# A change to a kernel

A Trainium2 kernel in raw Bass. Each change is traced through the code before it is run; then its result is given, and at the end why.

## The inputs

From the reference program:

~~~python
D_MODEL = 1024
BATCH = 1
SEQ = 128
DEPTH = 2
DEC_BATCH = 1
DEC_SEQ = 512
PAST_LEN = 128
GRID_W = 64
HEAD_DIM = 64
NA_HEADS = 8
NA_WIN_R = 8
NA_WIN_C = 16
GQA_HEADS = 8
GQA_KV_HEADS = 2
BRANCH_W = 512
N_BRANCH = 4
CONV_K = 3
POOL_WINDOWS = (2, 4, 8, 16)
POOL_GROUPS = 4
POOL_GW = BRANCH_W // POOL_GROUPS
N_EXPERTS = 16
EXPERT_FF = 1024
EC_CAPACITY = 2
Q_BLOCK = 128
ROPE_THETA = 10000.0
LN_EPS = 1e-6
RMS_EPS = 1e-6
N_MOD = 6
ADA_INIT = 0.5
DEEPNORM_ALPHA = (2 * DEPTH) ** 0.25
DEEPNORM_BETA = (8 * DEPTH) ** -0.25
NA_W = NA_HEADS * HEAD_DIM
GQA_QW = GQA_HEADS * HEAD_DIM
GQA_KW = GQA_KV_HEADS * HEAD_DIM
IN_SIZES = (NA_W, NA_W, NA_W, GQA_QW, GQA_KW, GQA_KW, BRANCH_W, BRANCH_W, BRANCH_W, BRANCH_W, N_BRANCH * D_MODEL)
IN_OFFSETS = tuple(int(v) for v in np.cumsum(IN_SIZES)[:-1])
IN_W = int(sum(IN_SIZES))
kernel_name = "hybrid_diffusion_gated_branch_trunk_step"
~~~

The reference program's inputs, by name, type and shape:

~~~text
x_prompt: float32 [1, 128, 1024]
x_sample: float32 [1, 512, 1024]
cache_na_k: float32 [1, 2, 128, 8, 64]
cache_na_v: float32 [1, 2, 128, 8, 64]
cache_gqa_k: float32 [1, 2, 128, 2, 64]
cache_gqa_v: float32 [1, 2, 128, 2, 64]
c: float32 [1, 1024]
c_ctx: float32 [1024]
w_ada: float32 [2, 1024, 6144]
b_ada: float32 [2, 6144]
w_in: float32 [2, 1024, 8448]
na_rpb: float32 [2, 8, 15, 31]
qn_g: float32 [2, 64]
kn_g: float32 [2, 64]
conv_w: float32 [2, 3, 512]
conv_b: float32 [2, 512]
pool_w: float32 [2, 4, 128, 128]
pool_scale: float32 [2, 512]
w_branch: float32 [2, 4, 512, 1024]
w_out: float32 [2, 1024, 1024]
ln1_g: float32 [2, 1024]
ln1_b: float32 [2, 1024]
ln2_g: float32 [2, 1024]
ln2_b: float32 [2, 1024]
w_router: float32 [2, 1024, 16]
w_gate: float32 [2, 16, 1024, 1024]
w_up: float32 [2, 16, 1024, 1024]
w_down: float32 [2, 16, 1024, 1024]
~~~

## The kernel

This version passes the check below. Parts that the changes do not touch are left out, as marked.

~~~python
from contextlib import ExitStack
import numpy as np
import concourse.bass as bass
from concourse import mybir
F32 = mybir.dt.float32
F32R = mybir.dt.float32r
BF16 = mybir.dt.bfloat16
U32 = mybir.dt.uint32
ALU = mybir.AluOpType
ACT = mybir.ActivationFunctionType
AX = mybir.AxisListType
P = 128
BANK = 512
D = 1024
DK = D // P
DEPTH = 2
LAT, CTX, PAST = 512, 128, 128
TOK = LAT + CTX
NT = TOK // P
NLT = LAT // P
HT = TOK // 2
GW = 64
GR = LAT // GW
HD = 64
NH = 8
# ... lines 26 to 29 left out
NE = 16
FF = 1024
FK = FF // P
CAP_L = 2 * LAT // NE
CAP_C = 2 * CTX // NE
CAP = CAP_L + CAP_C
# ... lines 36 to 44 left out
BIAS_W = KC + QC
# ... lines 46 to 51 left out
SLOT = DK * BANK
# ... lines 53 to 58 left out
SLOTS += [("wo", 0), ("wo", 1)]
# ... lines 60 to 66 left out
def slot_of(key):
    s = SLOTS.index(key)
# ... lines 69 to 74 left out
PRODUCT_NO = {key: n for n, key in enumerate(PRODUCTS)}
# ... lines 76 to 79 left out
def slot_key(key):
    kind, g = key
# ... lines 82 to 91 left out
def build_program(nc, x_sample, x_prompt, cna_k, cna_v, cg_k, cg_v, cond, small, w_ada, w_main, w_gkv,
# ... lines 93 to 95 left out
    with ExitStack() as ctx:
# ... lines 97 to 114 left out
        rope = sb("rope", [P, NLT, 2, HD])
        corr = sb("corr", [P, 4, 16])
        gate_cols = sb("gate_cols", [P, 32])[:, :]
        eps = sb("eps", [P, 1])
# ... lines 119 to 121 left out
        router = sb("router", [P, DK, NE])
# ... lines 123 to 129 left out
        mv = sb("mv", [P, 2, NT, 2])
        std = sb("std", [P, 2, NT])
        rstd = sb("rstd", [P, 2, NT])
        lg = sb("lg", [P, NT, 4 + NE])
        aff = sb("aff", [P, NT, NE])
        rsum = aff[:, :, :].rearrange("p a b -> p (a b)")[:, 0:NATT]
        vals = sb("vals", [NE, CAP])
        idx_u = sb("idx_u", [NE, CAP], U32)
        idx_f = sb("idx_f", [NE, CAP])
        idx_t = sb("idx_t", [CAP, NE + 1], U32)
        g_t = sb("g_t", [CAP, NE + 1])
        idx_cur = sb("idx_cur", [CAP, 2], U32)
        g_cur = sb("g_cur", [CAP, 2])
        class Carve:
            def __init__(self, arena, size):
                self.arena, self.size, self.at = arena, size, 0
            def take(self, *dims):
                n = int(np.prod(dims))
                a = self.arena[:, self.at:self.at + n]
                self.at += n
                assert self.at <= self.size, (self.at, self.size)
# ... lines 151 to 157 left out
        bias_at = c.at
        bias = c.take(NH, GR, BIAS_W)
        vwin_at = c.at
# ... lines 161 to 173 left out
        merged = c.take(DK, TOK)
        sg = c.take(2, TOK)
        prod = c.take(2, TOK)
        br_high_at = c.at
        c.take(BK, TOK)
        br_high = shared_r[:, br_high_at:c.at].rearrange("p (a b) -> p a b", a=BK)
        lnb = shared[:, c.at:c.at + D]
        L_high_at = c.at
# ... lines 182 to 184 left out
        affT = sg.rearrange("p a b -> p (a b)")[0:NE, 0:TOK]
# ... lines 186 to 193 left out
        hid_at = m.at
# ... lines 195 to 209 left out
        adarow = work[0:2, 0:2 * BANK].rearrange("p (a b) -> p a b", a=2)
# ... lines 211 to 216 left out
        vstage = br[:, 3].rearrange("p a b -> p (a b)")[:, 0:NLT * BW].rearrange("p (t n) -> p t n", t=NLT)
# ... lines 218 to 220 left out
        x1 = brf[:, 2048:4096].rearrange("p (a b) -> p a b", a=2)
        xa = brf[:, 4096:6144].rearrange("p (a b) -> p a b", a=2)
# ... lines 223 to 231 left out
        acc = [ctx.enter_context(nc.psum_tensor(f"acc{i}", [P, 2, BANK], F32)) for i in range(4)]
        accf = [a[:, :, :].rearrange("p a b -> p (a b)") for a in acc]
# ... lines 234 to 236 left out
        x1_scr = nc.dram_tensor("x1_scr", [TOK, D], F32, kind="Internal").ap()
        y_acc = nc.dram_tensor("y_acc", [TOK, D], F32, kind="Internal").ap()
        def out_rows(t):
            return y_sample[0, t * P:(t + 1) * P, :] if t < NLT else y_prompt[0, :, :]
# ... lines 241 to 255 left out
        x1_out = [sem(f"x1_out{i}") for i in range(2)]
# ... lines 257 to 327 left out
        y_full = sem("y_full")
        z_free = sem("z_free")
        var_ready = sem("var_ready")
        std1_ready = sem("std1_ready")
        x1_ready = sem("x1_ready")
        xa_ready = sem("xa_ready")
        x1T_full = sem("x1T_full")
        xmT_ready = sem("xmT_ready")
        r_full = sem("r_full")
        negl_ready = sem("negl_ready")
        el_ready = sem("el_ready")
        aff_ready = sem("aff_ready")
        affT_full = sem("affT_full")
        affT_copied = sem("affT_copied")
# ... lines 342 to 369 left out
        def unit(key, semaphore, count):
            freed_by[key] = (semaphore, count)
            plan.append(key)
# ... lines 373 to 396 left out
                unit(("g", t), g_copied, 2 * t + 2)
            for n in STEP_PRODUCTS[t]:
                kind, f = PROJ[n]
                unit(PROJ[n], pool_copied if kind == "pool" else c_copied, f + 1)
            if t >= 1:
                unit(("gt", t - 1), gt_copied, 2 * (t - 1) + 2)
        unit(("gc",), gc_copied, 1)
        for f in range(BK):
            unit(("ch", f), u_ready, f + 1)
            unit(("mix", f), mix_copied, f + 1)
        for f in range(BK):
            unit(("cb", f), conv_ready, f + 1)
        AFTER_ATT = len(plan)
        for g in range(4 * DK):
            unit(("L", g), sig_ready, g + 1)
            unit(("B", g), prod_done, g + 1)
        for t in range(NT + 3):
            if t < NT:
                unit(("y", t), z_free, t + 1)
            if 2 <= t < NT + 2:
                unit(("r", t - 2), el_ready, t - 1)
            if t >= 3:
                unit(("affT", t - 3), affT_copied, t - 2)
            if 1 <= t < NT + 1:
                unit(("x1T", t - 1), xmT_ready, DK * t)
        unit(("sel",), sel_ready, 2)
# ... lines 423 to 428 stand in the diff
            return users[-1] if users else None
        def pair(key):
            return place[at[key]]
        def scores_at(a):
            return accf[(a % 4) // 2][:, (a % 2) * BANK:] if a < NA_UNITS else accf[a % 2]
        def turned_at(a):
            return acc[2][:, a % 2, :] if a < NA_UNITS else accf[2]
        def out_at(block):
            return acc[3][:, block % 2, :]
        def turned_free(a):
            return (pt_copied_act, a + 1) if a < NA_UNITS else (pt_copied_dve, a - NA_UNITS + 1)
        def halves(key):
            return acc[pair(key)][:, :, 0:HT]
        def by_half(a):
            return a.rearrange("p (a b) -> p a b", a=2)
        def released(key):
            kind, n = key
            if kind == "ada":
                return ada_done, n + 1
            if kind == "wo":
                return y_full, NT
            if kind == "gkv":
                return g_full, NT
            return product_done, max(PRODUCT_NO[p] for p in PRODUCTS if slot_key(p) == key) + 1
        def done(n):
            return product_done, n + 1
        def weight_tile(n):
# ... lines 456 to 458 left out
            width = 2 * P if kind == "gkv" else BANK
# ... lines 460 to 478 left out
        def value_tile(a, j):
# ... lines 480 to 484 left out
            tile = NT - 1 if b == NB else j if j < NLT else NT
            return gv[:, tile, g * HD:(g + 1) * HD]
        def bias_of(h, b):
            last = bias[:, h, GR - 1, BIAS_W - 1 - BIAS_AT[b]:BIAS_W - BIAS_AT[b]]
            return bc(last, (-BIAS_W, GR), (-1, KC))
        def group_cols(g):
            return slice(0, LAT) if g == 0 else slice(LAT, TOK)
        with nc.Block() as block:
# ... lines 493 to 502 left out
            def _(dve):
                nc.vector.memset(eps[:], EPS).then_inc(const_ready, 1)
# ... lines 505 to 508 left out
        with nc.Fori(0, DEPTH) as layer:
            with nc.Block() as block:
                @block.sync
                def _(sp):
                    src = {"ada": lambda i: w_ada[layer, i], "gkv": lambda i: w_gkv[layer],
                           "gate": lambda i: w_gate_in[layer, i], "wb": lambda i: w_branch[layer, i],
                           "wo": lambda i: w_out[layer, i]}
# ... lines 516 to 519 left out
                    for n, key in enumerate(SLOTS):
                        r, use = slot_of(key)
                        a = src[key[0]](key[1])
# ... lines 523 to 525 left out
                        if key == ("cb", 0):
                            sp.wait_ge(g_full, NT)
                            for row in range(GR):
                                for rr in range(GR):
                                    a = bias_rows[layer]
                                    sp.dma_start(bias[row:P:GR, :, rr, :],
                                                 bass.AP(a.tensor, a.offset + (row + rr) * 64,
                                                         [[1, QC], [15 * 64, NH], [1, BIAS_W]])).then_inc(bias_in, 16)
                        if n == 0:
                            sp.dma_start(xstage[:, 0:NLT, :], y_sample[0].rearrange("(t p) n -> p t n", p=P))\
                                .then_inc(x_in, 16)
                            sp.dma_start(xstage[:, NLT, :], y_prompt[0]).then_inc(x_in, 16)
# ... lines 538 to 547 left out
                    for n in range(EXP_RING):
                        if n < RING:
                            sp.wait_ge(*released([key for key in SLOTS if slot_of(key)[0] == n][-1]))
# ... lines 551 to 559 left out
                    last = NE // EXPERTS_IN_BODY - 1
# ... lines 561 to 566 left out
                def _(pe):
                    def acquire(key):
                        n = last_user(at[key])
                        if n is not None:
                            pe.wait_ge(*freed_by[plan[n]])
                        return accf[pair(key)]
                    def arrived(key):
                        r, use = slot_of(key)
# ... lines 575 to 579 left out
                    def product(key, rhs, groups=((0, HT), (BANK, HT))):
                        n = PRODUCT_NO[key]
                        pe.wait_ge(w_ready, n + 1)
                        out = acquire(key)
# ... lines 584 to 610 left out
                    for i in range(ADA_SLOTS):
                        w = arrived(("ada", i))
                        out = acquire(("ada", i))
                        for k in range(DK):
                            mm = nc.tensor.matmul(out[0:2, 0:BANK], cvec[:, k, :], w[:, k * BANK:(k + 1) * BANK],
# ... lines 616 to 768 left out
                            product(("L", 0), h_cols)
                        if a >= 0:
                            values(a)
                        if a % NH == 1 and a > NH:
                            turn_block(a // NH - 1)
                    turn_block(NBLK - 1)
                    def branch_cols(n):
                        def rhs(k, i):
                            high, low = br_high[:, k, :], br_r[:, n, k, :]
                            if n == 0:
                                if i == 0:
                                    return tuple(a[:, 0:LAT].rearrange("p (b i r) -> p r b i", b=NB, i=QC)
                                                 for a in (high, low))
                                return high[:, LAT:TOK], low[:, LAT:TOK]
                            return high[:, i * HT:(i + 1) * HT], low[:, i * HT:(i + 1) * HT]
                        return rhs
                    pe.wait_ge(ot_copied, NBLK)
                    pe.wait_ge(*turned_free(NATT - 1))
                    for g in range(4 * DK):
                        n = merge_unit(g)[0]
                        if g:
                            product(("L", g), h_cols)
                        pe.wait_ge(br_ready, BK * (n + 1))
                        if n == 0:
                            product(("B", g), branch_cols(n), ((0, LAT), (LAT, CTX)))
                        else:
                            product(("B", g), branch_cols(n))
# ... lines 796 to 810 stand in the diff
                            for k in range(DK):
                                mm = nc.tensor.matmul(out[:, 0:NE], xmT[:, t % 2, k, :], router[:, k, :],
                                                      start=(k == 0), stop=(k == DK - 1))
                            mm.then_inc(r_full, 1)
                        if t >= 3:
                            pe.wait_ge(aff_ready, t - 2)
                            out = acquire(("affT", t - 3))
                            nc.tensor.transpose(out[0:NE, 0:P], aff[:, t - 3, :], ident[:]).then_inc(affT_full, 1)
                        if 1 <= t < NT + 1:
                            pe.wait_ge(x1_ready, t)
                            out = acquire(("x1T", t - 1))
                            for k in range(DK):
# ... lines 823 to 828 stand in the diff
                    nc.tensor.transpose(out[0:CAP, NE:2 * NE], vals[:, :], ident[0:NE, 0:NE]).then_inc(sel_full, 1)
                    def split_block(i, n):
                        pe.wait_ge(exp_ready, splits(i, n))
                        return exp_high[n % HIGHS], exp_slot_r[n % EXP_RING]
                    def three(out, x_high, x_low, w_high, w_low, start, stop):
                        nc.tensor.matmul(out, x_high, w_high, start=start, stop=False)
                        nc.tensor.matmul(out, x_high, w_low, start=False, stop=False)
                        return nc.tensor.matmul(out, x_low, w_high, start=False, stop=stop)
                    def half_product(i, j, part, pair_no, half):
                        w_high, w_low = split_block(i, PER_EXPERT * j + part)
                        for k in range(DK):
                            rows, cols = slice(k * CAP, (k + 1) * CAP), slice(k * BANK, (k + 1) * BANK)
                            mm = three(acc[pair_no][0:CAP, half, :], xs_high[:, j, rows], xsT_r[:, j, rows],
                                       w_high[:, cols], w_low[:, cols], k == 0, k == DK - 1)
                        mm.then_inc(part_done[part], 1)
                    def down_product(i, j, half):
                        n = PER_EXPERT * j + 4 + half
                        if half == 0:
                            w_high, w_low = split_block(i, n)
                        else:
                            pe.wait_ge(exp_full[n % EXP_RING], arrivals(i, n))
                            w = exp_slot[n % EXP_RING]
                        for c in range(2):
                            for k in range(4):
                                rows = slice(k * CAP, (k + 1) * CAP)
                                cols = slice(k * D + c * BANK, k * D + (c + 1) * BANK)
                                out = acc[2][0:CAP, c, :]
# ... lines 856 to 861 left out
                    def turn_hidden(half):
                        for k in range(4):
                            mm = nc.tensor.transpose(acc[3][:, 0, k * CAP:(k + 1) * CAP],
                                                     hdn[:, half * BANK + k * P:half * BANK + (k + 1) * P],
# ... lines 866 to 874 left out
                    pe.wait_ge(gather_done, layer * (16 * (NE + 1)) + 16)
# ... lines 876 to 878 left out
                    with pe.Fori(0, NE // EXPERTS_IN_BODY) as i:
                        for j in range(EXPERTS_IN_BODY):
# ... lines 881 to 893 left out
                            pe.wait_ge(gather_done, layer * (16 * (NE + 1)) + i * (16 * EXPERTS_IN_BODY) + 16 * (j + 2))
# ... lines 895 to 906 left out
                def _(act):
# ... lines 908 to 925 left out
                    for i in range(ADA_SLOTS):
# ... lines 927 to 929 left out
                        nc.scalar.activation(adarow[:, i % 2, :], accf[pair(("ada", i))][0:2, 0:BANK], copy)\
                            .then_inc(ada_copied, 1)
                        if i == 0:
                            for t in range(NT):
                                act.wait_ge(xt_full, t + 1)
                                nc.scalar.activation(hT[:, :, t * P:(t + 1) * P],
                                                     accf[pair(("xt", t))].rearrange("p (k n) -> p k n", k=DK), copy)\
# ... lines 937 to 944 left out
                    for f in range(BK):
                        high_ahead_of(PRODUCT_NO["q", f])
                        a = acc[pair(("q", f))]
# ... lines 948 to 957 left out
                    nc.scalar.activation(grow[:], accf[pair(("gateT",))][0:32, 0:P], copy).then_inc(gateT_copied, 1)
# ... lines 959 to 963 left out
                    for f in range(BK):
                        high_ahead_of(PRODUCT_NO["v", f])
                        nc.scalar.activation(by_half(vT[:, f, :]), halves(("v", f)), copy).then_inc(vraw_copied, 1)
                        if f == 0:
                            act.wait_ge(kc_full, 1)
                            nc.scalar.activation(na_kT[:, :, TOK:TOK + PAST],
                                                 accf[pair(("kc",))][:, 0:BW].rearrange("p (f n) -> p f n", f=BK), copy)\
                                .then_inc(kc_copied, 1)
                            act.wait_ge(ks_full, 1)
                            nc.scalar.activation(k_state, accf[pair(("ks",))][:, 0:BW], copy).then_inc(ks_copied, 1)
# ... lines 974 to 979 left out
                    for t in range(NT):
                        act.wait_ge(v_full, t + 1)
                        nc.scalar.activation(vstage[:, t, :] if t < NLT else vctx, accf[pair(("vt", t))][:, 0:BW], copy)\
# ... lines 983 to 993 left out
                    for t in range(NT + 1):
                        if t < NT:
                            act.wait_ge(g_full, t + 1)
                            a = accf[pair(("g", t))]
# ... lines 998 to 1002 left out
                            nc.scalar.activation(qk_std[:, t, :], qk_ss[:, t, :], ACT.Sqrt, bias=eps[:, 0:1],
# ... lines 1004 to 1011 left out
                        if t >= 1:
                            act.wait_ge(gt_full, t)
                            a = accf[pair(("gt", t - 1))]
# ... lines 1015 to 1026 left out
                    nc.scalar.activation(gkT[:, :, TOK:TOK + PAST],
                                         accf[pair(("gc",))][:, 0:2 * P].rearrange("p (f n) -> p f n", f=KVH), copy)\
                        .then_inc(gc_copied, 1)
                    act.wait_ge(small_in, 16)
                    for f in range(4):
                        high_weights(PRODUCT_NO["ch", f] + 1)
                        act.wait_ge(mix_full, f + 1)
                        nc.scalar.activation(br[:, 3, f, :], accf[pair(("mix", f))][:, 0:TOK], copy,
                                             scale=smallp[:, 64 + f:65 + f]).then_inc(mix_copied, 1)
                    def load_windows(first):
                        for b in range(first, first + 2):
                            for half in range(2):
                                rows = v_scr.rearrange("(r c) n -> r c n", c=GW)[4 * half:4 * half + 4,
                                                                               KEY_COL[b]:KEY_COL[b] + KC, :]
                                act.dma_start(vwin[:, 2 * b + half, :], rows).then_inc(vwin_in[first // 2], 16)
# ... lines 1042 to 1048 left out
                    def exps(a):
# ... lines 1050 to 1053 left out
                        nc.scalar.activation(probs[:, a % 3, 0:n], scores_at(a)[:, 0:n], ACT.Exp,
                                             bias=negmax[:, a:a + 1], accum_out=sums[:, a:a + 1])\
# ... lines 1056 to 1090 left out
                    def load_ln(n, dst, signal):
                        a = ln_p[layer, n]
                        act.dma_start(dst, bass.AP(a.tensor, a.offset, [[0, P], [1, D]])).then_inc(signal, 16)
                    for g in range(2):
                        act.dma_start(gate1[:, g, :].rearrange("p (k n) -> p k n", k=DK),
                                      bass.AP(gate_scr.tensor, gate_scr.offset + g * P, [[0, P], [2 * P, DK], [1, P]]))\
                            .then_inc(gate1_in, 16)
                    for g in range(4 * DK):
                        if g + 1 < 4 * DK:
                            high_weights(PRODUCT_NO["L", g + 1])
                            high_weights(PRODUCT_NO["B", g + 1])
                        if g and g % DK == 0:
                            act.wait_ge(*done(PRODUCT_NO["B", g - 1]))
                            high_branch(g // DK)
                        act.wait_ge(*done(PRODUCT_NO["L", g]))
                        if g >= 2:
                            act.wait_ge(prod_done, g - 1)
                        nc.scalar.activation(by_half(sg[:, g % 2, :]), halves(("L", g)), ACT.Sigmoid)\
                            .then_inc(sig_ready, 1)
                    def load_x(t):
                        if t >= 2:
                            act.wait_ge(z_free, t - 1)
                        act.dma_start(xin[:, t % 2, :], out_rows(t)).then_inc(xin_in[t % 2], 16)
                    act.wait_ge(prod_done, 4 * DK)
                    act.wait_ge(merged_add, 3 * DK)
                    load_ln(0, lng, ln1_in)
                    load_ln(1, lnb, ln1_in)
# ... lines 1118 to 1133 stand in the diff
                                                 bias=lg[:, t - 2, 1:2], accum_out=lg[:, t - 2, 2:3])\
                                .then_inc(el_ready, 1)
                        if 1 <= t < NT + 1:
                            act.wait_ge(x1T_full, t)
                            if t >= 3:
                                act.wait_ge(r_full, t - 2)
                            g = 0 if t - 1 < NLT else 1
                            for k in range(DK):
                                nc.scalar.activation(xmT[:, (t - 1) % 2, k, :],
# ... lines 1143 to 1148 stand in the diff
                    load_ln(2, lng, ln2_in)
                    load_ln(3, lnb, ln2_in)
                    act.wait_ge(y_full, NT)
                    for g, lo, hi in ((0, 0, CAP_L), (1, CAP_L, CAP)):
                        act.dma_start(gate2[lo:hi, :].rearrange("p (k n) -> p k n", k=DK),
                                      bass.AP(gate_scr.tensor, gate_scr.offset + (16 + g) * P,
                                              [[0, hi - lo], [2 * P, DK], [1, P]])).then_inc(gate2_in, 16)
                    def high_block(i, n, first=False):
                        act.wait_ge(exp_full[n % EXP_RING], arrivals(i, n))
                        if not first:
                            act.wait_ge(*multiplied(i, n - HIGHS))
                        nc.scalar.activation(exp_high[n % HIGHS], exp_slot[n % EXP_RING], copy).then_inc(exp_high_ready, 1)
                    act.wait_ge(*done(len(PRODUCTS) - 1))
                    for p in range(2):
                        act.wait_ge(x1_out[p], 32 * ((NT + 1 - p) // 2))
                    high_block(0, 0, first=True)
                    high_block(0, 1, first=True)
                    def experts_act(i, last):
                        for j in range(EXPERTS_IN_BODY):
                            e1 = i * EXPERTS_IN_BODY + (j + 1)
                            e2 = i * (2 * EXPERTS_IN_BODY) + 2 * (j + 1)
                            n = PER_EXPERT * j
                            def silu(half):
                                cols = slice(half * BANK, (half + 1) * BANK)
                                act.wait_ge((gate0_done, gate1_done)[half], e1)
                                act.wait_ge(hidden_ready, e2 - 1 + half)
                                nc.scalar.activation(act_s[:, cols], acc[0][0:CAP, half, :], ACT.Silu)\
# ... lines 1176 to 1192 left out
                    with act.Fori(0, NE // EXPERTS_IN_BODY - 1) as i:
                        experts_act(i, False)
                    experts_act(NE // EXPERTS_IN_BODY - 1, True)
                    act.wait_ge(scatter_done, layer * (16 * NE) + 16 * NE)
                    for t in range(2):
                        act.dma_start(xin[:, t % 2, :], y_acc[t * P:(t + 1) * P, :]).then_inc(zin_in[t % 2], 16)
                    for t in range(NT):
                        act.wait_ge(var2_ready, t + 1)
                        nc.scalar.activation(std[:, 1, t:t + 1], mv[:, 1, t, 1:2], ACT.Sqrt, bias=eps[:, 0:1])\
                            .then_inc(std2_ready, 1)
                        act.wait_ge(x2_ready, t + 1)
                        act.dma_start(out_rows(t), x1[:, t % 2, :]).then_inc(x2_out[t % 2], 16)
                        if t + 2 < NT:
                            act.dma_start(xin[:, t % 2, :], y_acc[(t + 2) * P:(t + 3) * P, :]).then_inc(zin_in[t % 2], 16)
# ... lines 1207 to 1209 left out
                def _(dve):
                    v = nc.vector
                    chained = [0]
                    def link(ins):
                        chained[0] += 1
                        ins.then_inc(dve_step, 1)
                        dve.wait_ge(dve_step, chained[0])
# ... lines 1217 to 1226 left out
                    link(modulation(0, 16, o_bank))
                    link(v.tensor_scalar(mod[:, :, 8:16], mod[:, :, 8:16], 1.0, None, ALU.add))
                    dve.wait_ge(xt_copied, NT)
                    for k in range(DK):
                        for g in range(2):
                            x = hT[:, k, group_cols(g)]
                            v.tensor_scalar(x, x, mod[:, g, 8 + k:9 + k], mod[:, g, k:k + 1], ALU.mult, ALU.add)\
# ... lines 1234 to 1253 left out
                    for t in range(NT):
                        x = gtok[:, t % 2, 0:640]
                        dve.wait_ge(g_copied, 2 * t + 2)
                        link(v.tensor_tensor(t1, x, x, ALU.mult))
                        v.tensor_reduce(qk_ss[:, t, :], t1.rearrange("p (h d) -> p h d", d=HD), AX.X, ALU.add)\
                            .then_inc(ss_ready, 1)
                        dve.wait_ge(std_ready, t + 1)
                        link(v.reciprocal(qk_rstd[:, t, :], qk_std[:, t, :]))
                        xh = x.rearrange("p (h d) -> p h d", d=HD)
                        link(v.tensor_tensor(xh, xh, bc(qk_rstd[:, t, :], (1, 10), (0, HD)), ALU.mult))
                        link(v.tensor_tensor(xh[:, 0:NH, :], xh[:, 0:NH, :], bc(gain[:, 0, :], (0, NH), (1, HD)), ALU.mult))
                        link(v.tensor_tensor(xh[:, NH:10, :], xh[:, NH:10, :], bc(gain[:, 1, :], (0, KVH), (1, HD)), ALU.mult))
                        if t < NLT:
                            link(v.tensor_tensor(t1.rearrange("p (h d) -> p h d", d=HD), xh,
                                                 bc(rope[:, t, 0, :], (0, 10), (1, HD)), ALU.mult))
                            link(v.tensor_tensor(t2.rearrange("p (h d) -> p h d", d=HD), xh,
                                                 bc(rope[:, t, 1, :], (0, 10), (1, HD)), ALU.mult))
                            x4, c4, s4 = (z.rearrange("p (h q n) -> p h q n", h=20, q=2) for z in (x, t1, t2))
                            link(v.tensor_tensor(x4[:, :, 0, :], c4[:, :, 0, :], s4[:, :, 1, :], ALU.subtract))
                            link(v.tensor_tensor(x4[:, :, 1, :], s4[:, :, 0, :], c4[:, :, 1, :], ALU.add))
# ... lines 1274 to 1283 left out
                    for i in range(3):
                        link(v.memset(pu[i], 0.0))
                    def pooling(f, win):
# ... lines 1287 to 1290 left out
                        link(v.tensor_copy(u[:, 8:8 + LAT], br[:, 3, f, 0:LAT]))
                        link(v.tensor_copy(u[:, 24 + LAT:24 + TOK], br[:, 3, f, LAT:TOK]))
                        link(v.tensor_tensor(wa[:, 1:PW], u[:, 0:PW - 1], u[:, 1:PW], ALU.add))
                        cur, other, step, lo = wa, wb, 1, 1
                        while 2 * step < win:
                            lo += step
                            link(v.tensor_tensor(other[:, lo:PW - lo + 1], cur[:, lo - step:PW - lo + 1 - step],
                                                 cur[:, lo + step:PW - lo + 1 + step], ALU.add))
                            cur, other, step = other, cur, 2 * step
                        for at0, n in ((8, LAT), (24 + LAT, CTX)):
                            e = bc(cur[:, at0:at0 + 1], (n - 8, 2), (1, 8))
                            link(v.tensor_tensor(e, e, corr[:, f, :].rearrange("p (a b) -> p a b", a=2), ALU.mult))
                        for at0, n, o in ((8, LAT, 0), (24 + LAT, CTX, LAT)):
                            ins = v.scalar_tensor_tensor(out=br[:, 3, f, o:o + n], in0=cur[:, at0:at0 + n],
                                                         scalar=1.0 / win, in1=u[:, at0:at0 + n],
                                                         op0=ALU.mult, op1=ALU.subtract)
                            if o == 0:
                                link(ins)
                        ins.then_inc(pool_ready, 1)
                    for f, win in enumerate(POOL_WINDOWS):
# ... lines 1311 to 1315 left out
                        v.tensor_tensor(u, halves(("ch", f)), u, ALU.mult).then_inc(u_ready, 1)
                    def conv_product(f):
                        dve.wait_ge(*done(PRODUCT_NO["cb", f]))
                        v.tensor_tensor(by_half(br[:, 2, f, :]), halves(("cb", f)), by_half(conv_y), ALU.mult)\
                            .then_inc(conv_ready, 1)
                    dve.wait_ge(pool_ready, 4)
                    for f in range(BK):
# ... lines 1323 to 1329 left out
                        link(v.tensor_scalar(conv_y, u, tap[1], smallp[:, 60 + f:61 + f], ALU.mult, ALU.add))
                        for lo, hi in ((0, LAT), (LAT, TOK)):
                            link(v.scalar_tensor_tensor(out=conv_y[:, lo + 1:hi], in0=u[:, lo:hi - 1], scalar=tap[0],
                                                        in1=conv_y[:, lo + 1:hi], op0=ALU.mult, op1=ALU.add))
                            link(v.scalar_tensor_tensor(out=conv_y[:, lo:hi - 1], in0=u[:, lo + 1:hi], scalar=tap[2],
                                                        in1=conv_y[:, lo:hi - 1], op0=ALU.mult, op1=ALU.add))
                        if f < BK - 1:
                            conv_product(f)
                    def maxima(a):
# ... lines 1339 to 1342 left out
                        if kind == "na" and b < NB:
# ... lines 1344 to 1346 left out
                            link(v.tensor_tensor(win, win, bias_of(h, b), ALU.add))
                        v.reduce_max(negmax[:, a:a + 1], out[:, 0:n], AX.X, negate=True).then_inc(rowmax_ready, 1)
                    def block_norm(j):
                        dve.wait_ge(pv_done, NH * (j + 1))
                        link(v.reciprocal(rsum[:, NH * j:NH * (j + 1)], sums[:, NH * j:NH * (j + 1)]))
                        if j >= 2:
                            dve.wait_ge(ot_full, j - 1)
                        v.tensor_tensor(otok[:, j % 2, :].rearrange("p (h d) -> p h d", d=HD),
                                        out_at(j).rearrange("p (h d) -> p h d", d=HD),
                                        bc(rsum[:, NH * j:NH * (j + 1)], (1, NH), (0, HD)), ALU.mult)\
# ... lines 1357 to 1381 left out
                    for g in range(4 * DK):
                        if g + 1 < 4 * DK:
                            low_weights(PRODUCT_NO["L", g + 1])
                            low_weights(PRODUCT_NO["B", g + 1])
                        n, _, d = merge_unit(g)
                        if g and g % DK == 0:
                            low_branch(n)
                        a = accf[pair(("B", g))][:, 0:TOK] if n == 0 else halves(("B", g))
                        gates = sg[:, g % 2, :] if n == 0 else by_half(sg[:, g % 2, :])
                        dve.wait_ge(sig_ready, g + 1)
                        dve.wait_ge(*done(PRODUCT_NO["B", g]))
                        if n == 0:
                            v.tensor_tensor(merged[:, d, :], a, gates, ALU.mult).then_inc(prod_done, 1)
                            continue
                        if added:
                            dve.wait_ge(merged_add, added)
                        added += 1
                        v.tensor_tensor(by_half(prod[:, g % 2, :]), a, gates, ALU.mult).then_inc(prod_done, 1)
                        dve.wait_ge(prod_done, g + 1)
                        v.tensor_tensor(merged[:, d, :], merged[:, d, :], prod[:, g % 2, :], ALU.add)\
                            .then_inc(merged_add, 1)
                    def layer_norm(n, t, z, out, var_ready, std_ready, got):
                        for j in range(2):
                            link(v.bn_stats(stats[:, n, t, 6 * j:6 * j + 6], z[:, j * BANK:(j + 1) * BANK]))
                        v.bn_aggr(mv[:, n, t, :], stats[:, n, t, :]).then_inc(var_ready, 1)
                        dve.wait_ge(std_ready, t + 1)
                        link(v.reciprocal(rstd[:, n, t:t + 1], std[:, n, t:t + 1]))
                        link(v.tensor_scalar(z, z, mv[:, n, t, 0:1], rstd[:, n, t:t + 1], ALU.subtract, ALU.mult))
                        link(v.tensor_tensor(z, z, lng, ALU.mult))
# ... lines 1411 to 1417 stand in the diff
                            dve.wait_ge(y_full, t + 1)
                            link(v.tensor_tensor(z, accf[pair(("y", t))], gate1[:, g, :], ALU.mult))
                            dve.wait_ge(xin_in[t % 2], 16 * (t // 2 + 1))
                            v.scalar_tensor_tensor(out=z, in0=xin[:, t % 2, :], scalar=ALPHA, in1=z,
                                                   op0=ALU.mult, op1=ALU.add).then_inc(z_free, 1)
                            dve.wait_ge(z_free, t + 1)
                            if t >= 2:
                                dve.wait_ge(x1T_full, t - 1)
                                dve.wait_ge(x1_out[t % 2], 32 * (t // 2))
                            layer_norm(0, t, z, x1[:, t % 2, :], var_ready, std1_ready, x1_ready)
# ... lines 1428 to 1455 stand in the diff
                    dve.wait_ge(sel_full, 1)
                    a = accf[pair(("sel",))]
                    link(v.tensor_copy(idx_t[:, NE:NE + 1], a[0:CAP, 0:1]))
                    link(v.tensor_copy(g_t[:, NE:NE + 1], a[0:CAP, NE:NE + 1]))
                    v.tensor_copy(idx_t[:, 0:NE], a[0:CAP, 0:NE]).then_inc(sel_ready, 1)
                    v.tensor_copy(g_t[:, 0:NE], a[0:CAP, NE:2 * NE]).then_inc(sel_ready, 1)
                    dve.wait_ge(sel_ready, 2)
                    dve.sem_inc(hidden_ready, 2)
                    dve.sem_inc(ye_ready, 1)
                    def choose(e, j, first):
                        v.tensor_copy(idx_cur[:, j:j + 1], idx_t[:, bass.ds(e, 1)]).then_inc(first, 1)
                        v.tensor_copy(g_cur[:, j:j + 1], g_t[:, bass.ds(e, 1)]).then_inc(sel_cur, 1)
                    def modulate(b, half, sem_, count):
                        x = xsT[:, b, :]
                        def parts(a, base, step):
                            return bc(a[:, base:base + 1], (CAP, 4), (1, step))
                        for vec, op in ((32 + 4 * half, ALU.mult), (24 + 4 * half, ALU.add)):
                            for g, c0, n in ((0, 0, CAP_L), (1, CAP_L, CAP_C)):
                                dst = parts(x, 4 * CAP * half + c0, n)
                                src = parts(acc[3][:, 1, :], c0, n) if op == ALU.mult else dst
                                v.tensor_tensor(dst, src, bc(mod[:, g, vec:vec + 1], (1, 4), (0, n)), op)\
                                    .then_inc(sem_, 1)
                            dve.wait_ge(sem_, count + (2 if op == ALU.mult else 4))
                        cols = slice(4 * CAP * half, 4 * CAP * (half + 1))
                        v.tensor_copy(xs_high[:, b, cols], x[:, cols]).then_inc(sem_, 1)
                        dve.wait_ge(sem_, count + 5)
# ... lines 1482 to 1497 left out
                    def experts_dve(i, last):
                        for j in range(EXPERTS_IN_BODY):
# ... lines 1500 to 1504 left out
                            def hidden(half):
                                cols = slice(half * BANK, (half + 1) * BANK)
                                dve.wait_ge((up0_done, up1_done)[half], e1)
                                dve.wait_ge(silu_done, e2 + 1 + half)
                                v.tensor_tensor(hdn[:, cols], acc[1][0:CAP, half, :], act_s[:, cols], ALU.mult)\
# ... lines 1510 to 1530 left out
                            v.scalar_tensor_tensor(out=ye[:, j, :], in0=accf[2][0:CAP, :], scalar=g_cur[:, j:j + 1],
                                                   in1=gate2, op0=ALU.mult, op1=ALU.mult).then_inc(ye_ready, 1)
                    with dve.Fori(0, NE // EXPERTS_IN_BODY - 1) as i:
                        experts_dve(i, False)
                    experts_dve(NE // EXPERTS_IN_BODY - 1, True)
                    dve.wait_ge(ln2_in, 32)
                    for t in range(NT):
# ... lines 1538 to 1540 left out
                        layer_norm(1, t, xin[:, t % 2, :], x1[:, t % 2, :], var2_ready, std2_ready, x2_ready)
                @block.gpsimd
                def _(pool):
                    pool.sem_inc(ye_free, 2)
                    for p in range(2):
                        pool.wait_ge(x1_out[p], 32 * ((NT + 1 - p) // 2))
                    def gather(j):
                        pool.indirect_dma_start(xs[:, j, :], None, x1_scr,
# ... lines 1549 to 1552 left out
                    with pool.Fori(0, NE // EXPERTS_IN_BODY) as i:
                        for j in range(EXPERTS_IN_BODY):
# ... lines 1555 to 1560 left out
                            pool.indirect_dma_start(y_acc, bass.IndirectOffsetOnAxis(ap=idx_cur[:, j:j + 1], axis=0),
                                                    ye[:, j, :], None, compute_op=ALU.add).then_inc(scatter_done, 16)
                            pool.wait_ge(scatter_done, layer * (16 * NE) + i * (16 * EXPERTS_IN_BODY) + 16 * (j + 1))
                            pool.sem_inc(ye_free, 1)
                    pool.wait_ge(gather_done, layer * (16 * (NE + 1)) + 16 * (NE + 1))
            nc.multi_engine_barrier(nc.engines, sems_to_clear=range(cleared_from.num, cleared_to.num + 1))
def layout(inputs):
    a = {k: np.asarray(v) for k, v in inputs.items()}
# ... lines 1569 to 1576 left out
    gate, up = (blocks(a[n], DK, BANK) for n in ("w_gate", "w_up"))
    down = a["w_down"].reshape(DEPTH, NE, 2, 4, P, D).swapaxes(3, 4).reshape(DEPTH, NE, 2, P, SLOT)
# ... lines 1579 to 1585 left out
    gates = w_in[:, :, offs[-1]:].reshape(L, D, 4, 2, BANK).transpose(0, 3, 2, 1, 4)
    out = {
# ... lines 1588 to 1594 left out
        "w_ada": blocks(a["w_ada"], DK, BANK),
        "w_main": np.stack([blocks(col[n], DK, BANK)[:, 0] for n in MAIN if n != "gkv"], axis=1),
        "w_gkv": blocks(np.concatenate([col["gk"], col["gv"]], axis=-1), DK, 2 * P)[:, 0],
        "w_gate_in": blocks(gates, DK, BANK).reshape(L, 8, P, SLOT),
        "w_branch": blocks(a["w_branch"], BK, BANK).transpose(0, 2, 1, 3, 4).reshape(L, 8, P, BK * BANK),
        "w_out": blocks(a["w_out"], DK, BANK),
        "bias_rows": np.pad(a["na_rpb"], ((0, 0), (0, 0), (0, 0), (QC, QC)))[:, :, ::-1, ::-1],
        "pool_w": a["pool_w"].transpose(0, 2, 1, 3),
        "w_router": a["w_router"].reshape(L, DK, P, NE).transpose(0, 2, 1, 3),
# ... lines 1604 to 1608 left out
    return {k: np.ascontiguousarray(v) for k, v in out.items()}
def shape_constants():
# ... lines 1611 to 1625 left out
    rope = rope.reshape(NLT, P, 2, HD).transpose(1, 0, 2, 3)
# ... lines 1627 to 1637 left out
def kernel(**inputs):
# ... lines 1639 to 1642 left out
    args = {n: nc.dram_tensor(n, a.shape, F32, kind="ExternalInput").ap() for n, a in arrays.items()}
    for n, shape in OUTS.items():
# ... lines 1645 to 1650 left out
~~~

## The check

Each version is built for the chip and then run in the instruction-level simulator with its race detector on. The run must end, and the outputs must be finite and agree with the reference within bounds. A version can fail by a data race, a semaphore race, a deadlock, NaN or inf, wrong values, a read of memory that it has not written, or a refusal by the build. The simulator fills memory that was never written with NaN and refuses most reads of bytes that still belong to an earlier tile. The race detector takes semaphore waits and drains, with what follows from them, as order. Queue order serves between TensorE's matmuls and transposes, except in the row-tile case below; on another engine it does not order a compute instruction's write after an earlier compute instruction's read, whatever the distance. It also counts as data races, when nothing orders them, two engines on one PSUM bank and 32-partition quadrant, reads included; two matmuls from different row tiles of one tiling mode into one bank and quadrant; and two Pool instructions in which different Q7 cores both read or both write the same 16 partitions, the cores being counted from each operand's start partition. A wait on an engine's compute instruction covers its earlier compute instructions. Most reads of SBUF or PSUM bytes last written under another tensor's name are refused, padding included.

## Change 1, to the kernel above

~~~diff
--- before.py
+++ after.py
@@ -423,6 +423,9 @@
         at = {key: n for n, key in enumerate(plan)}
         place = [n % 3 if n < AFTER_ATT else (n - AFTER_ATT) % 3 for n in range(len(plan))]
         place[at["cb", 2]], place[at["cb", 3]] = 2, 3
+        for key, n in at.items():
+            if key[0] in ("y", "x1T", "r", "affT"):
+                place[n] = {"y": key[1] % 2, "x1T": 2, "r": 3, "affT": 3}[key[0]]
         def last_user(n):
             first = 0 if n < AFTER_ATT else AFTER_ATT
             users = [i for i in range(first, n) if place[i] == place[n]]
@@ -796,15 +799,16 @@
                     pe.wait_ge(merged_add, 2 * 4 * 4 - 2 * 4)
                     pe.wait_ge(prod_done, 4 * DK)
                     wo = [arrived(("wo", j)) for j in range(2)]
+                    def half_output(out, t, j):
+                        for k in range(DK):
+                            mm = nc.tensor.matmul(out[:, j * BANK:(j + 1) * BANK], merged[:, k, t * P:(t + 1) * P],
+                                                  wo[j][:, k * BANK:(k + 1) * BANK],
+                                                  start=(k == 0), stop=(k == DK - 1))
+                        return mm
                     for t in range(NT + 3):
                         if t < NT:
                             out = acquire(("y", t))
-                            for j in range(2):
-                                for k in range(DK):
-                                    mm = nc.tensor.matmul(out[:, j * BANK:(j + 1) * BANK], merged[:, k, t * P:(t + 1) * P],
-                                                          wo[j][:, k * BANK:(k + 1) * BANK],
-                                                          start=(k == 0), stop=(k == DK - 1))
-                            mm.then_inc(y_full, 1)
+                            half_output(out, t, 0)
                         if 2 <= t < NT + 2:
                             pe.wait_ge(xmT_ready, DK * (t - 1))
                             out = acquire(("r", t - 2))
@@ -823,6 +827,8 @@
                                 mm = nc.tensor.transpose(out[:, k * P:(k + 1) * P],
                                                          x1[:, (t - 1) % 2, k * P:(k + 1) * P], ident[:])
                             mm.then_inc(x1T_full, 1)
+                        if t < NT:
+                            half_output(accf[pair(("y", t))], t, 1).then_inc(y_full, 1)
                     pe.wait_ge(topk_ready, 1)
                     out = acquire(("sel",))
                     nc.tensor.transpose(out[0:CAP, 0:NE], idx_f[:, :], ident[0:NE, 0:NE])
@@ -1118,16 +1124,6 @@
                     load_x(0)
                     load_x(1)
                     for t in range(NT + 2):
-                        if t < NT:
-                            act.wait_ge(var_ready, t + 1)
-                            nc.scalar.activation(std[:, 0, t:t + 1], mv[:, 0, t, 1:2], ACT.Sqrt, bias=eps[:, 0:1])\
-                                .then_inc(std1_ready, 1)
-                            if t + 2 < NT:
-                                load_x(t + 2)
-                            act.wait_ge(x1_ready, t + 1)
-                            act.dma_start(x1_scr[t * P:(t + 1) * P, :], x1[:, t % 2, :]).then_inc(x1_out[t % 2], 16)
-                            act.wait_ge(xa_ready, t + 1)
-                            act.dma_start(y_acc[t * P:(t + 1) * P, :], xa[:, t % 2, :]).then_inc(x1_out[t % 2], 16)
                         if t >= 2:
                             act.wait_ge(negl_ready, t - 1)
                             nc.scalar.activation(lg[:, t - 2, 4:4 + NE], accf[pair(("r", t - 2))][:, 0:NE], ACT.Exp,
@@ -1143,6 +1139,16 @@
                                                      accf[pair(("x1T", t - 1))][:, k * P:(k + 1) * P], ACT.Identity,
                                                      scale=mod[:, g, 32 + k:33 + k], bias=mod[:, g, 24 + k:25 + k])\
                                     .then_inc(xmT_ready, 1)
+                        if t < NT:
+                            act.wait_ge(var_ready, t + 1)
+                            nc.scalar.activation(std[:, 0, t:t + 1], mv[:, 0, t, 1:2], ACT.Sqrt, bias=eps[:, 0:1])\
+                                .then_inc(std1_ready, 1)
+                            if t + 2 < NT:
+                                load_x(t + 2)
+                            act.wait_ge(x1_ready, t + 1)
+                            act.dma_start(x1_scr[t * P:(t + 1) * P, :], x1[:, t % 2, :]).then_inc(x1_out[t % 2], 16)
+                            act.wait_ge(xa_ready, t + 1)
+                            act.dma_start(y_acc[t * P:(t + 1) * P, :], xa[:, t % 2, :]).then_inc(x1_out[t % 2], 16)
                     act.sem_inc(silu_done, 2)
                     act.sem_inc(hT_copied, 2)
                     act.wait_ge(xa_ready, NT)
@@ -1411,7 +1417,31 @@
                         v.tensor_tensor(out, z, lnb, ALU.add).then_inc(got, 1)
                     dve.wait_ge(ln1_in, 32)
                     dve.wait_ge(gate1_in, 32)
+                    def choice(g, cap, first):
+                        row = affT[:, group_cols(g)]
+                        for r in range(cap // 8):
+                            v8 = vals[:, first + 8 * r:first + 8 * r + 8]
+                            link(v.max(v8, row))
+                            link(v.max_index(idx_u[:, first + 8 * r:first + 8 * r + 8], v8, row))
+                            link(v.match_replace(row, v8, row, -1.0))
                     for t in range(NT + 3):
+                        if 2 <= t < NT + 2:
+                            q = t - 2
+                            a = accf[pair(("r", q))][:, 0:NE]
+                            dve.wait_ge(r_full, q + 1)
+                            v.reduce_max(lg[:, q, 1:2], a, AX.X, negate=True).then_inc(negl_ready, 1)
+                            dve.wait_ge(el_ready, q + 1)
+                            link(v.reciprocal(lg[:, q, 3:4], lg[:, q, 2:3]))
+                            v.tensor_scalar(aff[:, q, :], lg[:, q, 4:4 + NE], lg[:, q, 3:4], None, ALU.mult)\
+                                .then_inc(aff_ready, 1)
+                        if t >= 3:
+                            q = t - 3
+                            dve.wait_ge(affT_full, q + 1)
+                            v.tensor_copy(affT[:, q * P:(q + 1) * P], accf[pair(("affT", q))][0:NE, 0:P])\
+                                .then_inc(affT_copied, 1)
+                            if q == NLT - 1:
+                                dve.wait_ge(affT_copied, NLT)
+                                choice(0, CAP_L, 0)
                         if t < NT:
                             g = 0 if t < NLT else 1
                             z = zt[:, t % 2, :]
@@ -1428,28 +1458,8 @@
                             dve.wait_ge(x1_ready, t + 1)
                             v.tensor_scalar(xa[:, t % 2, :], x1[:, t % 2, :], ALPHA, None, ALU.mult)\
                                 .then_inc(xa_ready, 1)
-                        if 2 <= t < NT + 2:
-                            q = t - 2
-                            a = accf[pair(("r", q))][:, 0:NE]
-                            dve.wait_ge(r_full, q + 1)
-                            v.reduce_max(lg[:, q, 1:2], a, AX.X, negate=True).then_inc(negl_ready, 1)
-                            dve.wait_ge(el_ready, q + 1)
-                            link(v.reciprocal(lg[:, q, 3:4], lg[:, q, 2:3]))
-                            v.tensor_scalar(aff[:, q, :], lg[:, q, 4:4 + NE], lg[:, q, 3:4], None, ALU.mult)\
-                                .then_inc(aff_ready, 1)
-                        if t >= 3:
-                            q = t - 3
-                            dve.wait_ge(affT_full, q + 1)
-                            v.tensor_copy(affT[:, q * P:(q + 1) * P], accf[pair(("affT", q))][0:NE, 0:P])\
-                                .then_inc(affT_copied, 1)
                     dve.wait_ge(affT_copied, NT)
-                    for g, cap, first in ((0, CAP_L, 0), (1, CAP_C, CAP_L)):
-                        row = affT[:, group_cols(g)]
-                        for r in range(cap // 8):
-                            v8 = vals[:, first + 8 * r:first + 8 * r + 8]
-                            link(v.max(v8, row))
-                            link(v.max_index(idx_u[:, first + 8 * r:first + 8 * r + 8], v8, row))
-                            link(v.match_replace(row, v8, row, -1.0))
+                    choice(1, CAP_C, CAP_L)
                     link(v.tensor_copy(idx_f[:, 0:CAP_L], idx_u[:, 0:CAP_L]))
                     v.tensor_scalar(idx_f[:, CAP_L:CAP], idx_u[:, CAP_L:CAP], float(LAT), None, ALU.add)\
                         .then_inc(topk_ready, 1)
~~~

### Trace

1. The hunks, in order.
 - Plan: `place[n] = {"y": key[1] % 2, "x1T": 2, "r": 3, "affT": 3}` moves the tail units to fixed PSUM pairs acc[0]/acc[1], acc[2], acc[3].
 - PE: `half_output(out, t, j)` splits y(t). Half 0 opens the trip, half 1 follows x1T(t-1) and carries `y_full`.
 - ACT: the std/x1/xa group moves from the head of the trip to its end.
 - DVE: `choice(g, cap, first)` is new. The r and affT groups move ahead of the y group, and `choice(0, CAP_L, 0)` runs at q == 3 (`vals`, `idx_u`, `affT`).
 - DVE tail: only `choice(1, CAP_C, CAP_L)` is left.

2. Do the new places still give correct `last_user` waits? NT = 5, and L/B make 64 units after AFTER_ATT with places index % 3.
 - y0 (pair 0) follows index 63, B31: `prod_done` 32. y1 (pair 1) follows index 61, B30: `prod_done` 31. y2, y3 and y4 follow y(t-2): `z_free` t-1.
 - x1T0 (pair 2) follows index 62, L31: `sig_ready` 32. Later ones follow x1T before them: `xmT_ready` 8 per tile.
 - Pair 3 in plan order is r0, r1, affT0, r2, affT1, r3, affT2, r4, affT3, affT4. The waits are r1: `el_ready` 1; affT0: `el_ready` 2; r2: `affT_copied` 1; affT1: `el_ready` 3; affT4: `affT_copied` 4.
 - sel has index 84, so it stays in pair 0 and now follows y4: `z_free` 5.
 PE issues r, affT, x1T in exactly the plan order, so each predecessor is the true one.

3. r0 finds no earlier user of pair 3, so `acquire` emits no wait. Who read acc[3] last? The attention outputs `out_at(block)` are in acc[3], read by DVE in `block_norm`, and "cb" 3 is also placed there. PE runs `pe.wait_ge(ot_copied, NBLK)` before the B products, and the copied output turns come from `otok`, which `block_norm` wrote. The last "cb" reader ends the conv branch, and PE passes `br_ready` for every branch n before its B products. The signalling lines of the turn and of `br_ready` are partly left out. On the printed lines acc[3] is idle well before r0.

4. Do r and affT sharing bank 0 of acc[3] collide? For r1 DVE runs `reduce_max` into `negl_ready` 2, ACT waits for it, runs Exp and raises `el_ready` 2. PE waits for `el_ready` 2 before the affT0 transpose, so both readers are finished by what follows from that one wait. DVE copies affT0, raises `affT_copied` 1, and r2 waits for it. Closed in both directions.

5. Does splitting y(t) harm accumulation? Half 0 fills columns 0:512 and half 1 columns 512:1024, which are two banks of one pair. The r, affT and x1T matmuls issued between lie in acc[3] and acc[2]. The Trainium skill's PSUM page says that `first_mm` clears bits in its own 2 KiB bank only, so no open group loses its bits. `y_full` sits on half 1's last matmul, and MATMULs complete in program order by the TensorE page, so half 0 is covered as well. Half 1 takes `accf[pair(("y", t))]`, acquired in the same trip, and DVE cannot read it before `y_full` t+1.

6. Can the new order deadlock? First trips:
 - t=0: PE y0 to `y_full` 1. DVE reaches `var_ready` 1, ACT gives `std1_ready` 1, DVE gives `x1_ready` 1 and `xa_ready` 1, and ACT issues its DMAs and load_x(2).
 - t=1: PE half y1, x1T0 after `x1_ready` 1, half y1 to `y_full` 2. ACT turns x1T0 into `xmT_ready` 8, then waits for `var_ready` 2, which DVE gives from y1.
 - t=2: PE half y2 after `z_free` 1, r0 after `xmT_ready` 8, x1T1 after `x1_ready` 2, then `y_full` 3. DVE starts with r0, ACT starts with Exp r0, and DVE takes `el_ready` 1 and only then y2. Its waits for `x1T_full` 1 and `x1_out[0]` 32 come from trips 1 and 0.

7. Middle trip t=3: PE runs half y3 (`z_free` 2), r1 (`xmT_ready` 16, ACT trip 2), and affT0. affT0 needs `aff_ready` 1 (DVE trip 2) and `el_ready` 2, from the first items of DVE and ACT trip 3. Those two engines reach trip 3 once y2 is done, and `y_full` 3 was raised in PE trip 2. Next come x1T2 (`x1_ready` 3, DVE trip 2) and half 1 to `y_full` 4. DVE waits for `affT_full` 1 before y3, and PE issues affT0 without needing anything from y3. ACT waits for `x1T_full` 3 and then `var_ready` 4. No circle.

8. Last trips. t=5: r3, affT2, x1T4 after `x1_ready` 5 from DVE trip 4. t=6: r4 after `xmT_ready` 40 and `affT_copied` 3, affT3 after `el_ready` 5. t=7: affT4 after `aff_ready` 5 and `affT_copied` 4. `choice(0)` sits after DVE's fourth copy increment, so it delays affT4's copy only. Both `t < NT` guards keep y away from t=5 to 7.

9. Is early selection sound? `choice(0)` waits for `affT_copied` NLT = 4, so columns 0:512 are written. Its three instructions per round are linked through `dve_step`: 8 rounds fill `vals` and `idx_u` columns 0:64. The later affT4 copy writes columns 512:640, and `choice(1)` reads those after `affT_copied` 5, in 2 rounds for columns 64:80. `match_replace` touches `row` of its own group. affT lies over `sg`, whose last readers are the gate products; PE passes `prod_done` 32 before any y, so those are over.

10. Slot reuse after the reordering.
 - `xmT` slot (t-1)%2 is rewritten by ACT behind `r_full` t-2, which counts r(t-3), its previous reader.
 - x1 slot t%2 is rewritten by DVE after `x1T_full` t-1 and `x1_out` 32*(t//2). ACT issued the second of those DMAs only after `xa_ready`, so the DVE read for xa is covered too.
 - `load_x(t)` still waits for `z_free` t-1, and DVE still waits for the `xin_in` slot.
 - ACT leaves the loop and passes `xa_ready` NT before reloading lng and lnb, so no layer norm is still reading them.

11. The experts reuse all four pairs. PE has passed `z_free` 5 at sel (pairs 0 and 1), `xmT_ready` 40 at r4 (pair 2) and `topk_ready`, which follows affT4's copy (pair 3). sel's own readers raise `sel_ready` 2 before DVE prepares the expert counters; PE's expert waits are partly left out and the diff does not alter them.

12. The new operands keep engine and memory: PE writes fp32 PSUM, and DVE and ACT read one PSUM input per instruction. `half_output` and `choice` name only objects defined before use. No fault was found. The riskiest access is affT written over r in bank 0 of acc[3], closed by `acquire` waiting for `el_ready`; next is r0's missing wait, closed by `ot_copied`. The forecast is a pass.

Verdict before the run: it passes the check (chance of passing: 88 in 100).

### Result

The version passed the check.

## Why change 1 passed

A near version deadlocked:

~~~text
DeadlockException: Deadlock detected!
simulate(): machine quiescent with 41 timeline(s) still parked — deadlock:
  core 0 I-10064: parked on SemWait { wait: SyncWait { sync_type: semaphore, id: 195, ant_name: Some("y_full"), wait_mode: sem_ge_imm, wait_value: Some(5), wait_reg: None }, receive_overhead_ns: 0 }
  core 0 I-6434: parked on SemWait { wait: SyncWait { sync_type: semaphore, id: 196, ant_name: Some("z_free"), wait_mode: sem_ge_imm, wait_value: Some(4), wait_reg: None }, receive_overhead_ns: 29 }
[cut]
~~~

From that version to this one:

~~~diff
--- before.py
+++ after.py
@@ -424,4 +424,7 @@
         place = [n % 3 if n < AFTER_ATT else (n - AFTER_ATT) % 3 for n in range(len(plan))]
         place[at["cb", 2]], place[at["cb", 3]] = 2, 3
+        for key, n in at.items():
+            if key[0] in ("y", "x1T", "r", "affT"):
+                place[n] = {"y": key[1] % 2, "x1T": 2, "r": 3, "affT": 3}[key[0]]
         def last_user(n):
             first = 0 if n < AFTER_ATT else AFTER_ATT
~~~

The place that could most easily break is the y(t) unit, which stays open across the r, affT and x1T steps: `y_full` rises only with half 1, and `z_free` only after that. Any unit issued between the halves must therefore not reuse y(t)'s pair, because `acquire` waits on `freed_by` of the pair's last user. This rule comes from the code.

The added `place[n] = {"y": key[1] % 2, "x1T": 2, "r": 3, "affT": 3}[key[0]]` ensures it: y uses pairs 0 and 1, the others 2 and 3.

The near version lacks those lines and keeps `(n - AFTER_ATT) % 3`. Counted from AFTER_ATT, y3 is 70 and x1T2 is 73, both in pair 1. At t=3 the PE issues half 0 of y3, then x1T2 waits for `z_free` 4. That needs `y_full` 4, raised by half 1 of y3, queued behind x1T2. The message shows exactly a wait for `z_free` 4; x1T2 is the only unit with that predecessor, so I-6434 is very likely its acquire. The `y_full` 5 wait is likely the sync engine's, which reloads a "wo" slot only after `return y_full, NT` in `released`; ACT cannot have come to `act.wait_ge(y_full, NT)`, since in trip 3 it first waits for `x1T_full` 3. By the same count x1T3 (77) would meet y4 (74) in pair 2; that point was not reached. The other parked waits are cut.

On a chip. No chip run of this version is shown, and a pass in the simulator leaves that open.

The trace in hindsight. Steps 2 and 7 decided it. Step 2 put y on pairs 0 and 1, x1T on pair 2, and showed that x1T follows an earlier x1T. Step 7 ran t=3, the trip where the near version sticks, and found no circle. It lists only `x1_ready` 3 for x1T2, but step 2 supplies its acquire wait, `xmT_ready` 16.

Step 12 ranked affT over r in acc[3] as riskiest; the near run shows that x1T against the open y was the sharper risk.

Step 3 rests partly on left-out signals for acc[3], and step 11 on left-out expert waits. The simulator pass settles both for this run only.

To carry over. When a product is split so that other units are issued between its halves, compute which buffer each of those units gets: one that must wait for the still open product, on the same in-order queue, deadlocks.
